# A change to a kernel

A Trainium2 kernel in raw Bass. Each change is traced through the code before it is run; then its result is given, and at the end why.

## The inputs

From the reference program:

~~~python
D_MODEL = 1024
BATCH = 1
SEQ = 256
DEPTH = 2
N_META = 16
D_MIX = D_MODEL
POOL_WIDTH = D_MIX // 4
POOL_WINDOWS = (2, 4, 8, 16)
POOL_GROUP = POOL_WIDTH // len(POOL_WINDOWS)
CONV_WIDTH = D_MIX // 4
CONV_K = 3
GLA_WIDTH = D_MIX // 2
GLA_HEADS = 4
GLA_DV = GLA_WIDTH // GLA_HEADS
GLA_DK = GLA_DV // 2
GLA_KW = GLA_HEADS * GLA_DK
GLA_GATE_RANK = 16
GLA_TAU = 16.0
GLA_CHUNK = 64
D_FF = 2816
FFN_RESID = 0.5
EPS = 1e-6
PROJ_SIZES = (POOL_WIDTH, CONV_WIDTH, CONV_WIDTH, CONV_WIDTH, GLA_KW, GLA_KW, GLA_WIDTH, GLA_GATE_RANK, GLA_WIDTH)
D_PROJ = sum(PROJ_SIZES)
kernel_name = 'hymba_pool_conv_gla_macaron_block'
_drawn_inputs = setup_inputs
def setup_inputs(seed: int = 0) -> dict:
    key = jax.random.key(seed)
    ks = jax.random.split(key, 22)
    f32 = jnp.float32
    nrm = lambda k, shape, s: jax.random.normal(k, shape, f32) * s
    gain = lambda k, shape: 1.0 + 0.02 * jax.random.normal(k, shape, f32)
    return {
        'x': nrm(ks[0], (BATCH, SEQ, D_MODEL), 1.0),
        'meta': nrm(ks[1], (N_META, D_MODEL), 1.0),
        'ffn1_pre': gain(ks[2], (DEPTH, D_MODEL)),
        'ffn1_post': gain(ks[3], (DEPTH, D_MODEL)),
        'ffn1_wg': nrm(ks[4], (DEPTH, D_MODEL, D_FF), D_MODEL ** -0.5),
        'ffn1_wu': nrm(ks[5], (DEPTH, D_MODEL, D_FF), D_MODEL ** -0.5),
        'ffn1_wd': nrm(ks[6], (DEPTH, D_FF, D_MODEL), D_FF ** -0.5),
        'mix_pre': gain(ks[7], (DEPTH, D_MODEL)),
        'mix_post': gain(ks[8], (DEPTH, D_MODEL)),
        'w_in': nrm(ks[9], (DEPTH, D_MODEL, D_PROJ), D_MODEL ** -0.5),
        'pool_w': nrm(ks[10], (DEPTH, len(POOL_WINDOWS), POOL_GROUP, POOL_GROUP), POOL_GROUP ** -0.5),
        'pool_scale': gain(ks[11], (DEPTH, POOL_WIDTH)),
        'conv_w': nrm(ks[12], (DEPTH, CONV_K, CONV_WIDTH), CONV_K ** -0.5),
        'gla_w2': nrm(ks[13], (DEPTH, GLA_GATE_RANK, GLA_KW), GLA_GATE_RANK ** -0.5),
        'gla_b2': nrm(ks[14], (DEPTH, GLA_KW), 0.01),
        'gla_norm': gain(ks[15], (DEPTH, GLA_WIDTH)),
        'w_out': nrm(ks[16], (DEPTH, D_MIX, D_MODEL), D_MIX ** -0.5),
        'ffn2_pre': gain(ks[17], (DEPTH, D_MODEL)),
        'ffn2_post': gain(ks[18], (DEPTH, D_MODEL)),
        'ffn2_wg': nrm(ks[19], (DEPTH, D_MODEL, D_FF), D_MODEL ** -0.5),
        'ffn2_wu': nrm(ks[20], (DEPTH, D_MODEL, D_FF), D_MODEL ** -0.5),
        'ffn2_wd': nrm(ks[21], (DEPTH, D_FF, D_MODEL), D_FF ** -0.5),
    }
def setup_inputs(seed=0):
    import zlib
    import numpy as np
    out = dict(_drawn_inputs(seed))
    spreads = {}
    factors = {'ffn1_post': 3.232,
     'mix_post': 2.691,
     'pool_scale': 12.181,
     'gla_b2': 8.0,
     'gla_norm': 13.593,
     'ffn2_pre': 4.072,
     'ffn2_post': 16.417}
    for name, (base, spread) in spreads.items():
        noise = np.random.default_rng([zlib.crc32(name.encode()), seed]).standard_normal(out[name].shape)
        drawn = base * np.exp(spread * noise) if base else spread * noise
        out[name] = __import__('jax').numpy.asarray(drawn.astype(out[name].dtype))
    for name, factor in factors.items():
        out[name] = (out[name] * factor).astype(out[name].dtype)
    return out
~~~

## The kernel

This version passes the check below. Parts that the changes do not touch are left out, as marked.

~~~python
from contextlib import ExitStack
import numpy as np
import concourse.bass as bass
from concourse import mybir
ALU = mybir.AluOpType
ACT = mybir.ActivationFunctionType
F32 = mybir.dt.float32
F32R = mybir.dt.float32r
I32 = mybir.dt.int32
U32 = mybir.dt.uint32
P = 128
NMETA = 16
D = 1024
KT = D // P
FF = 2816
FT = FF // P
GROUPS = FT // 2
HEADS = 4
EPS = 1e-6
RING = 4
UNIT = 2048
DOWN_K = (6, 6, 5, 5)
# ... lines 23 to 29 stand in the diff
OUT = {name: n + 1 for n, name in enumerate(("q", "k", "pool", "cb", "cc", "cu", "g0", "g1"))}
EVACS = len(OUT)
POOL_WINDOWS = (2, 4, 8, 16)
BASE = 4
LEVELS = (8, 16, 32)
MASKED = 1 + len(LEVELS)
TAILED = 3
# ... lines 37 to 51 left out
def trunk(nc, x, meta, ffn1_pre, ffn1_post, ffn1_wg, ffn1_wu, ffn1_wd, mix_pre, mix_post, w_in,
# ... lines 53 to 55 left out
    T = SEQ + NMETA
    DEPTH = w_in.shape[0]
# ... lines 58 to 60 left out
    u0 = 0
    for layer in range(DEPTH):
        for kind in ("ffn1", "mix", "ffn2"):
            last = layer == DEPTH - 1
            phases.append(dict(
                kind=kind, layer=layer, u0=u0, b=len(phases),
                f=2 * layer + (kind == "ffn2"),
                m=layer,
                t_in=NMETA if last and kind == "ffn2" else 0,
                t_out=NMETA if last and kind != "ffn1" else 0))
            u0 += MIX_UNITS if kind == "mix" else FFN_UNITS
# ... lines 72 to 77 left out
    with ctx:
        def sb(name, shape, dt=F32):
            return ctx.enter_context(nc.sbuf_tensor(name, shape, dt))
        def sem(name):
            return ctx.enter_context(nc.semaphore(name))
        h = sb("h", [P, KT, T])
        x_hi = sb("x_hi", [P, KT, T], F32R)
# ... lines 85 to 87 left out
        raw = sb("raw", [P, RING, UNIT])
        w_hi = sb("w_hi", [P, RING, UNIT], F32R)
        w_lo = sb("w_lo", [P, RING, UNIT], F32R)
        cst = sb("cst", [P, P + 2 * T + MASKED * 32])
        w_glow = sb("w_glow", [P, DEPTH * KT, NMETA])
        r_tok = sb("r_tok", [P, 3])
        ones = sb("ones", [P, T])
        par = sb("par", [P, P])
# ... lines 96 to 98 left out
        w2 = sb("w2", [NMETA, DEPTH, 256])
        wp = sb("wp", [P, DEPTH, 2, P])
        ident = cst[:, 0:P]
        inv_count = cst[:, P:P + 2 * T].rearrange("p (a t) -> p a t", a=2)
        sq_odd = sb("sq_odd", [P, 2, T])
        mean4 = sb("mean4", [P, T // 4])
        root4 = sb("root4", [P, T // 4])
        def mask(n, rows, cols):
            at = P + 2 * T + n * 32
            return cst[0:rows, at:at + cols].bitcast(U32)
# ... lines 109 to 115 left out
        def place(name, shape, dt=F32):
            n = 4 * int(np.prod(shape[1:]))
            t = nc.alloc_sbuf_tensor_at(name, shape, dt, offset=arena_at + laid[0])
            laid[0] += n
            assert laid[0] <= arena_bytes, (name, laid[0], arena_bytes)
            return t
        hid_hi = place("hid_hi", [P, FT, T], F32R)
        hid_lo = place("hid_lo", [P, FT, T], F32R)
        gate = place("gate", [P, 2, 2, T])
        up = place("up", [P, 2, 2, T])
# ... lines 126 to 132 stand in the diff
        k = place("k", [P, 2, T])
        v = place("v", [P, 4, T])
        b = place("b", [P, 2, T])
        la = place("la", [P, 2, T])
        lt = place("lt", [P, 2, T])
        dec = place("dec", [P, 2, 2, T])
        qd = place("qd", [P, 2, 2, T])
        kd = place("kd", [P, 2, 2, T])
        v_tok = place("v_tok", [P, 3, 512])
        s_all = place("s_all", [P, 2, HEADS, T])
        s_c = place("s_c", [P, 2, 4, 32])
        s_last = place("s_last", [TAIL, 2, 2, TAIL])
        g_out = place("g_out", [P, 4, T])
        c_cu = place("c_cu", [P, 2, T])
        yq_hi = place("yq_hi", [P, 4, T], F32R)
        yq_lo = place("yq_lo", [P, 4, T], F32R)
        mid = place("mid", [P, 2, T // BASE])
        z_pad = place("z_pad", [P, 2, 2 + T])
        glow = z_pad[0:NMETA, 0, 2:2 + T]
        y_tmp = sq_odd
# ... lines 153 to 161 left out
        ps = ctx.enter_context(nc.psum_tensor("ps", [P, 8, 512], F32))
        raw_in = [sem(f"raw_in{i}") for i in range(RING)]
        unit_hi = sem("unit_hi")
        unit_lo = sem("unit_lo")
        unit_used = sem("unit_used")
        ident_in = sem("ident_in")
        gain_in = sem("gain_in")
        par_in = sem("par_in")
# ... lines 170 to 175 stand in the diff
        zeroed = sem("zeroed")
        ones_set = sem("ones_set")
        ends_tr = sem("ends_tr")
        staged = [sem(f"staged{i}") for i in range(4)]
        par_ready = sem("par_ready")
        h_ready = sem("h_ready")
        xh_ready = sem("xh_ready")
# ... lines 183 to 199 left out
        hid_lo_ready = sem("hid_lo_ready")
# ... lines 201 to 235 left out
        glow_in = sem("glow_in")
        glow_ready = sem("glow_ready")
# ... lines 238 to 244 left out
        C = {}
        rows = [("ffn1_pre", ffn1_pre, KT), ("ffn1_post", ffn1_post, KT), ("mix_pre", mix_pre, KT),
# ... lines 247 to 249 left out
        n_rows = 0
        for name, _, per in rows:
            C[name] = (n_rows, per)
            n_rows += DEPTH * per
        n_first = DEPTH * rows[0][2]
        def col(name, layer, i):
            base, per = C[name]
            c = base + layer * per + i
            return par[:, c:c + 1]
        def load_rows(eng, name, src, per, landed):
            r0 = C[name][0]
# ... lines 261 to 264 left out
            eng.dma_start(par_rows[r0:r0 + DEPTH * per, :], by_tile).then_inc(landed, 16)
# ... lines 266 to 269 left out
        def squares(blk, pair):
            if phases[blk]["kind"] == "mix":
                return sq_odd if pair % 2 else sq_even
            return sq_all[:, 2 * pair:2 * pair + 2]
        def spread(ph_t0, n):
            w = (T - ph_t0) // 4
            src = ps[:, 4:8, 0:w]
            return src if n == 1 else src.unsqueeze(1).to_broadcast([P, n, 4, w])
        def last_of(ph, what):
            return ph["u0"] + what + 1 + RING
        UP_UNITS = 2 * GROUPS
        def job_bank(j):
            return 4 + 2 * (j % 2)
        @block.sync
        def _(sp):
            def load(slot, value, *copies):
                sp.wait_ge(unit_lo, value)
                for dst, src in copies:
                    sp.dma_start(dst, src).then_inc(raw_in[slot], 16)
# ... lines 289 to 295 stand in the diff
                        sp.dma_start(x_tok[:, tt, cols], x[0, tt * P:(tt + 1) * P, cols]).then_inc(x_in[half], 16)
                    if half:
                        sp.dma_start(dst[:, 0, ks], wg[:, ks, 0:256]).then_inc(raw_in[0], 16)
                    sp.dma_start(dst[:, 1, ks], wu[:, ks, 0:256]).then_inc(raw_in[0] if half else first_in, 16)
            def other_rows():
                for name, src, per in rows[1:]:
                    load_rows(sp, name, src, per, par_in)
            def constant_loads():
                sp.dma_start(cst[:, P:], consts[:, P:]).then_inc(masks_in, 16)
                sp.dma_start(w2[:, :, :], gla_w2.rearrange("l r n -> r l n")).then_inc(mix_in, 16)
                for l in range(DEPTH):
                    sp.dma_start(w_glow[:, l * KT:(l + 1) * KT, :],
                                 w_in[l].rearrange("(k p) n -> p k n", p=P)[:, :, C_GLOW:C_GLOW + NMETA])\
                      .then_inc(glow_in, 16)
                sp.wait_ge(zeroed, 1)
                for g in range(2):
                    sp.dma_start(wp[g * 64:g * 64 + 64, :, :, g * 64:g * 64 + 64].rearrange("c l a d -> c (l a) d"),
                                 pool_w.rearrange("l (a g) c d -> g c (l a) d", g=2)[g]).then_inc(mix_in, 16)
            for ph in phases:
                u0, layer = ph["u0"], ph["layer"]
                if ph["kind"] != "mix":
                    wg, wu, wd = weights(ph)
                    def up_unit(j, value, cols):
                        slot = (u0 + j) % RING
                        dst = raw[:, slot].rearrange("p (s k n) -> p s k n", s=2, k=4)
                        ks = slice(4 * (j % 2), 4 * (j % 2) + 4)
                        load(slot, value, (dst[:, 0], wg[:, ks, cols]), (dst[:, 1], wu[:, ks, cols]))
                    for j in range(2):
                        if j == 0 and u0 == 0:
# ... lines 325 to 336 stand in the diff
                            slot = (u0 + UP_UNITS + j) % RING
                            dst = raw[:, slot, 0:nk * 256].rearrange("p (k n) -> p k n", k=nk)
                            cols = bass.ds(i * 256, 256)
                            load(slot, i * 4 + (u0 + UP_UNITS + j + 1),
                                 (dst[:, 0:3], wd[:, k0:k0 + 3, cols]), (dst[:, 3:nk], wd[:, k0 + 3:k0 + nk, cols]))
                            k0 += nk
                else:
                    wi = w_in[layer].rearrange("(k p) n -> p k n", p=P)
                    wo = w_out[layer].rearrange("(k p) n -> p k n", p=P)
                    def block_unit(j, w, k0, nk, c0, n):
                        slot = (u0 + j) % RING
                        dst = raw[:, slot, 0:nk * n].rearrange("p (k n) -> p k n", k=nk)
                        half = nk // 2
                        load(slot, u0 + j + 1, (dst[:, 0:half], w[:, k0:k0 + half, c0:c0 + n]),
                             (dst[:, half:nk], w[:, k0 + half:k0 + nk, c0:c0 + n]))
                    block_unit(0, wi, 0, 4, C_QK, 512)
                    block_unit(1, wi, 4, 4, C_QK, 512)
                    for j, (_, c0) in enumerate(PROJ):
                        block_unit(2 + j, wi, 0, 8, c0, 256)
                    for j in range(4):
                        block_unit(10 + j, wo, 4 * (j % 2), 4, 512 * (j // 2), 512)
            for n, (half, tt) in enumerate(((0, 0), (0, 1), (1, 0), (1, 1))):
                cols = slice(half * 512, half * 512 + 512)
                sp.wait_ge(staged[n], 1)
                sp.dma_start(out[0, tt * P:(tt + 1) * P, cols], out_tok[:, tt, cols]).then_inc(done_out, 16)
            sp.wait_ge(done_out, 64)
        @block.scalar
        def _(act):
# ... lines 365 to 369 left out
            load_rows(act, *rows[0], gain_in)
# ... lines 371 to 374 left out
            def high(slot, n, arrived, free):
                act.wait_ge(raw_in[slot], arrived)
                act.wait_ge(unit_used, free)
                act.activation(w_hi[:, slot, 0:n], raw[:, slot, 0:n], ACT.Copy).then_inc(unit_hi, 1)
            def high_unit(u, n):
                high(u % RING, n, 32 * (u // RING + 1), u + 1)
            def split_h(bnd, gain, layer, t0):
                for kk in range(KT):
                    act.wait_ge(h_ready, 8 * bnd + kk + 1)
                    act.activation(x_hi[:, kk, t0:T], h[:, kk, t0:T], ACT.Copy,
                                   scale=col(gain, layer, kk)).then_inc(xh_ready, 1)
                    act.activation(f[:, kk, t0:T], h[:, kk, t0:T], ACT.Square).then_inc(sq_ready, 1)
            def pair_evac(blk, pair, bank, t0, sem_, count):
                src = ps[:, bank:bank + 2, 0:T - t0]
                mix = phases[blk]["kind"] == "mix"
                if pair < 3:
                    act.wait_ge(sem_, count)
                    if pair == 2 and mix:
                        act.wait_ge(sq_used, 2 * phases[blk]["m"] + 1)
                    dst = squares(blk, pair)
                    act.activation(dst[:, :, t0:T], src, ACT.Square).then_inc(sq_pair, 1)
                    act.activation(f[:, 2 * pair:2 * pair + 2, t0:T], src, ACT.Copy).then_inc(pair_out, 1)
# ... lines 397 to 404 left out
            def high_x(kk):
                act.wait_ge(h_ready, kk + 1)
                act.activation(x_hi[:, kk, :], h[:, kk, :], ACT.Copy, scale=col("ffn1_pre", 0, kk)).then_inc(xh_ready, 1)
            def first_high(half):
                tiles = lambda w: w[:, 0].rearrange("p (s n) -> p s n", s=2)[:, :, 512 * half:512 * half + 512]
                if half:
                    act.wait_ge(raw_in[0], 32)
                else:
                    act.wait_ge(first_in, 32)
# ... lines 414 to 440 stand in the diff
                    fi = ph["f"]
                    def group(parity, ua, i4, i32, idx, dst, first=False):
                        high(ua % RING, UNIT, i32 + 32 * (ua // RING + 1), i4 + (ua + 1))
                        if first:
                            load_table(ACT.Silu)
                        act.wait_ge(gate_ready, idx)
                        act.activation(gate[:, parity, :, t0:T], gate[:, parity, :, t0:T], ACT.Silu)\
                           .then_inc(silu_done, 1)
                        high((ua + 1) % RING, UNIT, i32 + 32 * ((ua + 1) // RING + 1), i4 + (ua + 2))
                        act.wait_ge(hid_mul, idx)
                        act.activation(dst, up[:, parity, :, t0:T], ACT.Copy).then_inc(hid_hi_ready, 1)
                    group(0, u0 + RING, 0, 0, GROUPS * fi + 1, hid_hi[:, 0:2, t0:T], first=True)
                    with act.Fori(0, GROUPS // 2) as i:
                        for g in (1, 2):
                            group(g % 2, u0 + 2 * g + RING, i * 4, i * 32, i * 2 + (GROUPS * fi + g + 1),
                                  hid_hi[:, bass.ds(i * 4 + 2 * g, 2), t0:T])
                    d0 = u0 + UP_UNITS
                    for pair in range(KT // 2):
                        last_pair = pair == KT // 2 - 1
                        if last_pair:
                            load_table(ACT.Sqrt)
                        for j in range(4):
                            u = d0 + 4 * pair + j + RING
                            if not last_pair:
                                high_unit(u, DOWN_K[j] * 256)
                            elif j < 3 and bnd < NB - 1:
                                high_unit(u, UNIT)
                        pair_evac(bnd, pair, 4 + 2 * (pair % 2), t0, unit_used, last_of(ph, UP_UNITS + 4 * pair + 3))
                else:
                    m, t1 = ph["m"], ph["t_out"]
                    def ahead(j):
                        high_unit(u0 + j, UNIT)
# ... lines 473 to 521 left out
                    act.activation(r_tok[:, 0:2].unsqueeze(2),
# ... lines 523 to 570 left out
                    for a in range(4):
                        act.wait_ge(y_ready, 6 * m + a + 3)
                        high_y(x_hi[:, 4 + a, :], y_head[:, a, :])
# ... lines 574 to 577 left out
                    for pair in range(2):
                        pair_evac(bnd, pair, 2 * pair, t1, unit_used, last_of(ph, 11))
# ... lines 580 to 587 left out
            for n, bank in enumerate((0, 2, 1)):
                act.wait_ge(ends_tr, 2 + KT + n + 1)
# ... lines 590 to 592 left out
        def _(v_):
            own = [0]
            def mark(ins):
                ins.then_inc(dve, 1)
                own[0] += 1
                return own[0]
            def low(slot, n, count):
                v_.wait_ge(unit_hi, count)
                v_.tensor_tensor(w_lo[:, slot, 0:n], raw[:, slot, 0:n], f32(w_hi[:, slot, 0:n]), ALU.subtract)\
                  .then_inc(unit_lo, 1)
            def low_unit(u, n):
                low(u % RING, n, u + 1)
            def tok(r, a, t0):
                return r[:, t0:T].unsqueeze(1).to_broadcast([P, a, T - t0])
            def new_h(bnd, post, pre, layer, layer_pre, t0, final):
                def low_x(kk):
                    v_.wait_ge(xh_ready, 8 * bnd + kk + 1)
                    v_.scalar_tensor_tensor(x_lo[:, kk, t0:T], h[:, kk, t0:T], col(pre, layer_pre, kk),
                                            f32(x_hi[:, kk, t0:T]), ALU.mult, ALU.subtract).then_inc(xl_ready, 1)
                c = {}
                def scale(kk, n):
# ... lines 614 to 616 left out
                    c[kk] = c[kk + n - 1] = mark(v_.tensor_tensor(fq, fq, spread(t0, n), ALU.mult))
                def add(kk):
                    v_.wait_ge(dve, c[kk])
                    v_.scalar_tensor_tensor(h[:, kk, t0:T], f[:, kk, t0:T], col(post, layer, kk),
                                            h[:, kk, t0:T], ALU.mult, ALU.add).then_inc(h_ready, 1)
# ... lines 622 to 628 left out
                if not final:
# ... lines 630 to 632 left out
                    if phases[bnd]["kind"] == "mix":
# ... lines 634 to 636 left out
                        for j in range(4):
                            rows_ = slice(32 * j, 32 * j + NMETA)
                            last = v_.tensor_tensor(glow[:, j * w4:(j + 1) * w4], ps[rows_, 5, 0:w4], root4[rows_, 0:w4],
                                                    ALU.mult)
                        last.then_inc(glow_out, 1)
            def invert(root, count, done, t0):
                w4 = (T - t0) // 4
                v_.wait_ge(root, count)
# ... lines 645 to 651 stand in the diff
                    last = v_.tensor_scalar(par[:, cs], par[:, cs], 0.5, None, ALU.mult)
                c = mark(last)
                v_.wait_ge(dve, c)
                v_.sem_inc(par_ready, 1)
            v_.memset(ones[:, :], 1.0).then_inc(ones_set, 1)
            v_.memset(eps[:, :], EPS).then_inc(eps_set, 1)
            for _ in range(RING):
                v_.sem_inc(unit_lo, 1)
            v_.sem_inc(up_evac, 1)
            v_.sem_inc(up_evac, 1)
            def first_low(half):
                tiles = lambda w: w[:, 0].rearrange("p (s n) -> p s n", s=2)[:, :, 512 * half:512 * half + 512]
                if half:
                    v_.wait_ge(unit_hi, 1)
                else:
                    v_.wait_ge(first_hi, 1)
                v_.tensor_tensor(tiles(w_lo), tiles(raw), f32(tiles(w_hi)), ALU.subtract)\
                  .then_inc(unit_lo if half else first_lo, 1)
            v_.wait_ge(ends_tr, 1)
            v_.tensor_copy(par[:, 0:n_first], ps[:, 7, T:T + n_first]).then_inc(par_ready, 1)
            def low_x(kk):
# ... lines 673 to 692 stand in the diff
                u0, layer, bnd, t0 = ph["u0"], ph["layer"], ph["b"], ph["t_in"]
                low_unit(u0 + 3, UNIT)
                if ph["kind"] != "mix":
                    fi = ph["f"]
                    def group(parity, ua, i4, idx, first=False):
                        low(ua % RING, UNIT, i4 + (ua + 1))
                        if first:
# ... lines 700 to 703 left out
                        v_.tensor_tensor(gate[:, parity, :, t0:T], ps[:, bank:bank + 2, 0:T - t0],
                                         tok(r_pre, 2, t0), ALU.mult).then_inc(gate_ready, 1)
                        v_.tensor_tensor(up[:, parity, :, t0:T], ps[:, bank + 2:bank + 4, 0:T - t0],
                                         tok(r_pre, 2, t0), ALU.mult).then_inc(up_evac, 1)
                        low((ua + 1) % RING, UNIT, i4 + (ua + 2))
                    group(0, u0 + RING, 0, GROUPS * fi + 1, first=True)
                    with v_.Fori(0, GROUPS // 2) as i:
# ... lines 711 to 722 stand in the diff
                            u = d0 + 4 * pair + j + RING
                            if not last_pair:
# ... lines 725 to 730 stand in the diff
                    def ahead(j):
                        low_unit(u0 + j, UNIT)
                    def by_block(x_, bs, n):
                        return x_[:, :, 0:n].rearrange("p a (n s) -> p a n s", s=bs)
                    def exponents(j):
                        if j >= 2:
                            v_.wait_ge(q_dec, JOBS * m + j - 1)
                            v_.wait_ge(k_dec, JOBS * m + j - 1)
                        d = dec[:, j % 2]
                        if j == 0:
                            bb = by_block(b, BASE, T)
                            c = mark(v_.tensor_tensor(mid[:, :, :], bb[:, :, :, 0], bb[:, :, :, BASE - 1], ALU.add))
                            v_.wait_ge(dve, c)
                            ref = mid[:, :, :].unsqueeze(3).to_broadcast([P, 2, T // BASE, BASE])
                            v_.scalar_tensor_tensor(by_block(d, BASE, T), ref, -0.5, bb, ALU.mult, ALU.add)\
                              .then_inc(dec_arg, 1)
                        elif j < JOBS - 1:
# ... lines 748 to 750 left out
                            ref = bb[:, :, :, hf - 1:hf].to_broadcast([P, 2, n // bs, hf])
# ... lines 752 to 754 left out
                        else:
                            ref = b[:, :, 2 * P - 1:2 * P]
                            v_.tensor_tensor(d[:, :, 0:2 * P], ref.to_broadcast([P, 2, 2 * P]), b[:, :, 0:2 * P],
                                             ALU.subtract)
                            v_.tensor_tensor(d[:, :, 2 * P:T], b[:, :, 2 * P:T], ref.to_broadcast([P, 2, TAIL]),
# ... lines 760 to 768 left out
                    def k_decay(j):
# ... lines 770 to 774 left out
                        v_.tensor_tensor(keys(kd[:, j % 2]), keys(k), keys(d), ALU.mult).then_inc(k_dec, 1)
                    def take_scores(j):
# ... lines 777 to 781 left out
                        last = v_.copy_predicated(
                            s_c[:, :, :, :], mask(j, P, 32).unsqueeze(1).unsqueeze(1).to_broadcast([P, 2, 4, 32]), src)
                        if j < TAILED:
                            last = v_.copy_predicated(
                                s_last[:, :, :, :],
                                mask(j, TAIL, TAIL).unsqueeze(1).unsqueeze(1).to_broadcast([TAIL, 2, 2, TAIL]),
                                ps[0:TAIL, bank:bank + 2, P:P + 2 * TAIL].rearrange("p r (a t) -> p r a t", a=2))
                        last.then_inc(cp_out, 1)
                    def low_y(n, kk, src):
                        v_.wait_ge(y_hi, 8 * m + n)
                        hi, lo = (yq_hi, yq_lo) if kk < 4 else (x_hi, x_lo)
                        v_.tensor_tensor(lo[:, kk, :], src, f32(hi[:, kk, :]), ALU.subtract).then_inc(y_lo, 1)
                    def out_of_psum(name, dst, bank, used, by=r_pre):
                        v_.wait_ge(unit_used, last_of(ph, used))
                        v_.tensor_tensor(dst, ps[:, bank:bank + 2, 0:T], tok(by, 2, 0), ALU.mult).then_inc(m_evac, 1)
# ... lines 797 to 802 left out
                    v_.scalar_tensor_tensor(q[:, :, :], ps[:, 0:2, 0:T], 0.125, tok(r_pre, 2, 0), ALU.mult, ALU.mult)\
# ... lines 804 to 807 left out
                    c = mark(v_.scalar_tensor_tensor(flat(la), flat(la), 0.0, flat(lt), ALU.min, ALU.subtract))
                    v_.wait_ge(dve, c)
                    for a in range(2):
                        c = mark(v_.tensor_tensor_scan(b[:, a, :], ones[:, 0:T], la[:, a, :], 0.0, ALU.mult, ALU.add))
# ... lines 812 to 844 left out
                    for a in range(2):
                        v_.wait_ge(y_hi, 8 * m + a + 1)
                        v_.scalar_tensor_tensor(yq_lo[:, a, :], ps[:, 2 + a, 0:T], col("pool_scale", layer, a),
                                                f32(yq_hi[:, a, :]), ALU.mult, ALU.subtract).then_inc(y_lo, 1)
                    v_.wait_ge(m_evac, EVACS * m + OUT["cc"])
                    v_.wait_ge(unit_used, last_of(ph, 7))
                    v_.tensor_tensor(z_pad[:, :, 2:2 + T], ps[:, 0:2, 0:T], c_cu[:, :, :], ALU.mult).then_inc(m_evac, 1)
# ... lines 852 to 861 left out
                    for a in range(2):
                        v_.wait_ge(dve, c - 1 + a)
                        v_.tensor_tensor(c_cu[:, a, :], c_cu[:, a, :], c_b[:, a, :], ALU.mult).then_inc(y_ready, 1)
# ... lines 865 to 882 left out
                    for a in range(4):
                        v_.tensor_tensor(y_head[:, a, :], y_head[:, a, :], ps[:, 4 + a, 0:T], ALU.mult).then_inc(y_ready, 1)
# ... lines 885 to 897 left out
            v_.wait_ge(ends_tr, 2 + KT + 4)
            v_.tensor_copy(out_tok[:, 1, 512:1024], ps[:, 3, :]).then_inc(staged[3], 1)
        @block.gpsimd
        def _(pool):
# ... lines 902 to 904 left out
            for ph in phases:
                bnd, t0 = ph["b"], ph["t_in"]
                if ph["kind"] != "mix":
                    fi = ph["f"]
                    def group(parity, idx, dst_hi, dst_lo):
                        pool.wait_ge(silu_done, idx)
                        pool.wait_ge(up_evac, idx + 2)
                        pool.tensor_tensor(up[:, parity, :, t0:T], gate[:, parity, :, t0:T],
                                           up[:, parity, :, t0:T], ALU.mult).then_inc(hid_mul, 1)
# ... lines 914 to 921 left out
                else:
# ... lines 923 to 969 left out
                    own(pool.tensor_tensor(y_tmp[lo_, 1, :], win_a[lo_, 1, now], inv_count[lo_, 1], ALU.mult))
                    own(pool.tensor_tensor(win_b[hi_, 1, now], win_a[hi_, 1, now], win_a[hi_, 1, back(8)], ALU.add))
                    own(pool.tensor_tensor(y_tmp[hi_, 1, :], win_b[hi_, 1, now], inv_count[hi_, 1], ALU.mult))
# ... lines 973 to 978 left out
        def _(pe):
# ... lines 980 to 983 left out
            def unit(slot, count, view, k_list, m_list, bank, xs, t0, k_first, k_last, high=None, low=None,
                     m_sets=None, after=None, before_last=None, at=-1, between=None):
                pe.wait_ge(unit_lo, count)
                xh, xl = xs
                m_sets = m_sets or [m_list]
                def low_part(kk, kg, ms_):
                    pe.wait_ge(*low(kg))
                    for mm in ms_:
                        last = pe.matmul(ps[:, bank + mm, 0:T - t0], view(w_hi, kk, mm), xl[:, kg, t0:T],
                                         start=False, stop=kg == k_last)
                    return last
                for n, ms_ in enumerate(m_sets):
                    for kk, kg in enumerate(k_list):
                        if before_last and n == len(m_sets) - 1 and kk == at % len(k_list):
                            before_last()
                        outs = [ps[:, bank + mm, 0:T - t0] for mm in ms_]
                        if high:
                            pe.wait_ge(*high(kg))
                        for o, mm in zip(outs, ms_):
                            if not high:
                                last = mm3(o, view(w_hi, kk, mm), view(w_lo, kk, mm), xh[:, kg, t0:T], xl[:, kg, t0:T],
                                           kg == k_first, kg == k_last)
                            else:
                                pe.matmul(o, view(w_hi, kk, mm), xh[:, kg, t0:T], start=kg == k_first, stop=False)
                                pe.matmul(o, view(w_lo, kk, mm), xh[:, kg, t0:T], start=False, stop=False)
                        if high and kk:
                            low_part(kk - 1, kg - 1, ms_)
                    if high:
                        last = low_part(kk, kg, ms_)
                    if after and n < len(m_sets) - 1 and after[n] is not None:
# ... lines 1014 to 1017 left out
            def up_view(slot):
                def view(w, kk, mm):
                    tiles = w[:, slot].rearrange("p (s k n) -> p s k n", s=2, k=4)
                    return tiles[:, mm // 2, kk, (mm % 2) * P:(mm % 2 + 1) * P]
                return view
            def k_view(slot, nk, n):
                def view(w, kk, mm):
                    return w[:, slot, 0:nk * n].rearrange("p (k n) -> p k n", k=nk)[:, kk, mm * P:(mm + 1) * P]
                return view
# ... lines 1027 to 1038 left out
            def sum_pair(blk, t0, pair):
                pe.wait_ge(sq_pair, 5 * blk + pair + 1)
                mix = phases[blk]["kind"] == "mix"
                if pair == 0 and mix:
                    pe.wait_ge(pair_out, 4 * blk + 2)
                for n in range(2):
                    last = add_tile(3, squares(blk, pair)[:, n], t0, pair == 0 and n == 0, False)
                if pair < 2 and mix:
# ... lines 1047 to 1052 left out
            def opening(ph, view_of, t0):
                u0, bnd = ph["u0"], ph["b"]
# ... lines 1055 to 1066 left out
                def with_low(j):
                    view = view_of((u0 + j) % RING)
                    for kk in range(4):
                        kg = 4 * j + kk
                        if ph["kind"] == "mix" and kg == 2:
                            spread_pre()
                        if ph["kind"] == "mix" and kg == 5:
                            decay_gate()
                        pe.wait_ge(xl_ready, 8 * bnd + kg + 1)
                        for mm in range(4):
# ... lines 1077 to 1105 stand in the diff
                last.then_inc(ss_pre, 1)
                if ph["kind"] == "mix":
                    pe.wait_ge(glow_ready, 1)
                    w4 = T // 4
                    for kk in range(KT):
                        for j in range(4):
                            last = pe.matmul(ps[32 * j:32 * j + NMETA, 5, 0:w4], w_glow[:, ph["layer"] * KT + kk, :],
                                             h[:, kk, j * w4:(j + 1) * w4], start=kk == 0, stop=kk == KT - 1)
                    last.then_inc(glow_mm, 1)
                if bnd:
                    with_low(0)
                    if ph["kind"] != "mix":
                        spread_pre()
                    with_low(1)
                else:
                    with_low(1)
                    spread_pre()
            def stay_warm(bank, products):
                for _ in range(products):
                    pe.matmul(ps[:, bank, 0:T], ones[:, 0:P], ones[:, :], start=True, stop=True)
            for _ in range(RING):
                pe.sem_inc(unit_used, 1)
            pe.wait_ge(ones_set, 1)
            stay_warm(0, WARM_START)
            pe.wait_ge(ident_in, 16)
# ... lines 1131 to 1148 stand in the diff
                xs = (x_hi, x_lo)
                if ph["kind"] != "mix":
                    fi = ph["f"]
                    def group(parity, ja, i4, idx):
                        pe.wait_ge(up_evac, idx)
                        for j in range(2):
                            u = u0 + ja + j
                            unit(u % RING, i4 + (u + 1 + RING), up_view(u % RING), range(4 * j, 4 * j + 4), range(4),
                                 4 * parity, xs, t0, 0, KT - 1)
# ... lines 1158 to 1165 stand in the diff
                    d0 = u0 + UP_UNITS
                    hid = (hid_hi, hid_lo)
                    pe.wait_ge(up_evac, GROUPS * fi + GROUPS + 1)
# ... lines 1169 to 1174 stand in the diff
                        for j, nk in enumerate(DOWN_K):
                            u = d0 + 4 * pair + j
                            kw = {}
                            if pair == 0:
                                kw = dict(high=hid_tile, low=hid_tile)
                            if pair == 3 and j == 3:
                                def all_sums():
# ... lines 1182 to 1185 left out
                            unit(u % RING, u + 1 + RING, k_view(u % RING, nk, 256), range(k0, k0 + nk), range(2),
                                 4 + 2 * (pair % 2), hid, t0, 0, FT - 1, **kw)
                            k0 += nk
                    sum_tile(bnd, t0, 1)
                    t_end = t0
                else:
# ... lines 1192 to 1194 left out
                    def part(name, bank, k0, k1):
                        u = u0 + 2 + names.index(name)
                        view = k_view(u % RING, 8, 256)
                        if k0 == 0:
                            pe.wait_ge(unit_lo, u + 1 + RING)
                        for kk in range(k0, k1):
                            for mm in range(2):
                                last = mm3(ps[:, bank + mm, 0:T], view(w_hi, kk, mm), view(w_lo, kk, mm), x_hi[:, kk, :],
# ... lines 1203 to 1211 left out
                    def job(j):
# ... lines 1213 to 1215 left out
                        def score(s0, rows, r, at, a, s, t):
                            h_ = slice(64 * r, 64 * r + 64)
                            n = t.stop - t.start
                            return pe.matmul(ps[s0:s0 + rows, bank + r, at:at + n], kd[h_, j % 2, a, s], qd[h_, j % 2, a, t],
# ... lines 1220 to 1251 left out
                    for hh in range(HEADS):
                        for ch in range(2):
                            pe.transpose(ps[:, ch, hh * P:(hh + 1) * P], v[:, hh, ch * P:(ch + 1) * P], ident)
                        pe.matmul(ps[0:TAIL, 6, hh * P:(hh + 1) * P], v[:, hh, 2 * P:T], ident, start=True, stop=True)
                    for ch in range(2):
                        pe.transpose(ps[:, 7, ch * P:(ch + 1) * P], r_pre[:, ch * P:(ch + 1) * P], ident)
                    pe.matmul(ps[0:TAIL, 7, 2 * P:3 * P], r_pre[:, 2 * P:T], ident, start=True, stop=True)\
# ... lines 1259 to 1320 left out
                    y_waits = dict(high=lambda kg: (y_hi, 8 * m + kg + 1), low=lambda kg: (y_lo, 8 * m + kg + 1))
# ... lines 1322 to 1335 left out
            for half in range(2):
                for tt in range(2):
                    for kk in range(4 * half, 4 * half + 4):
                        pe.wait_ge(h_ready, 8 * NB + kk + 1)
                        last = pe.transpose(ps[:, 2 * tt + half, (kk % 4) * P:(kk % 4 + 1) * P],
                                            h[:, kk, NMETA + tt * P:NMETA + (tt + 1) * P], ident)
                    last.then_inc(ends_tr, 1)
# ... lines 1343 to 1357 left out
~~~

## The check

Each version is built for the chip and then run in the instruction-level simulator with its race detector on. The run must end, and the outputs must be finite and agree with the reference within bounds. A version can fail by a data race, a semaphore race, a deadlock, NaN or inf, wrong values, a read of memory that it has not written, or a refusal by the build. The simulator fills memory that was never written with NaN and refuses most reads of bytes that still belong to an earlier tile.

## Change 1, to the kernel above

~~~diff
--- before.py
+++ after.py
@@ -23,7 +23,7 @@
 LOG_DECAY_MIN = -50.0
 MIX_UNITS = 14
 TAU = 16.0
-WARM_START, WARM_BOUNDARY = 6, 3
+WARM_START, WARM_BOUNDARY = 4, 3
 C_QK = 1024
 C_GLOW = 2048
 PROJ = (("v0", 1536), ("v1", 1792), ("pool", 0), ("cb", 256), ("cc", 512), ("cu", 768), ("g0", 2064), ("g1", 2320))
@@ -126,7 +126,7 @@
         laid[0] = 0
         x_tok = place("x_tok", [P, 2, D])
         meta_tok = place("meta_tok", [NMETA, D])
-        par_rows = place("par_rows", [P, P])
+        par_rows = sq_odd[:, 0, 0:P]
         out_tok = place("out_tok", [P, 2, D])
         laid[0] = 0
         q = place("q", [P, 2, T])
@@ -170,6 +170,7 @@
         masks_in = sem("masks_in")
         mix_in = sem("mix_in")
         x_in = [sem(f"x_in{i}") for i in range(2)]
+        meta_in = sem("meta_in")
         first_in = sem("first_in")
         first_hi = sem("first_hi")
         first_lo = sem("first_lo")
@@ -289,7 +290,7 @@
             def first_unit():
                 wg, wu, _ = weights(phases[0])
                 dst = raw[:, 0].rearrange("p (s k n) -> p s k n", s=2, k=4)
-                sp.dma_start(meta_tok[:, :], meta).then_inc(x_in[0], 16)
+                sp.dma_start(meta_tok[:, :], meta).then_inc(meta_in, 16)
                 for half in range(2):
                     cols, ks = slice(half * 512, half * 512 + 512), slice(2 * half, 2 * half + 2)
                     for tt in range(2):
@@ -325,12 +326,12 @@
                             first_unit()
                         else:
                             up_unit(j, u0 + j + 1, slice(0, 256))
-                        if j == 1 and u0 == 0:
-                            other_rows()
-                            constant_loads()
                     with sp.Fori(0, GROUPS // 2) as i:
                         for j in range(4):
                             up_unit(2 + j, i * 4 + (u0 + 2 + j + 1), bass.ds(i * 512 + 256 + 256 * (j // 2), 256))
+                    if u0 == 0:
+                        other_rows()
+                        constant_loads()
                     with sp.Fori(0, KT // 2) as i:
                         k0 = 0
                         for j, nk in enumerate(DOWN_K):
@@ -414,27 +415,30 @@
                 act.activation(tiles(w_hi), tiles(raw), ACT.Copy).then_inc(unit_hi if half else first_hi, 1)
             first_high(0)
             act.wait_ge(par_ready, 1)
-            for kk in range(4):
-                high_x(kk)
+            high_x(0)
+            high_x(1)
             first_high(1)
+            high_x(2)
+            high_x(3)
+            high_unit(1, UNIT)
             for kk in range(4, KT):
                 high_x(kk)
-            high_unit(1, UNIT)
             for kk in range(KT):
                 act.activation(f[:, kk, :], h[:, kk, :], ACT.Square).then_inc(sq_ready, 1)
+            high_unit(2, UNIT)
             act.wait_ge(eps_set, 1)
             load_table(ACT.Sqrt)
+            high_unit(3, UNIT)
             for ph in phases:
                 u0, layer, bnd, t0 = ph["u0"], ph["layer"], ph["b"], ph["t_in"]
                 if bnd:
                     split_h(bnd, {"ffn1": "ffn1_pre", "mix": "mix_pre", "ffn2": "ffn2_pre"}[ph["kind"]], layer, t0)
-                else:
-                    high_unit(u0 + 2, UNIT)
                 w4 = (T - t0) // 4
                 act.wait_ge(ss_pre, bnd + 1)
                 act.activation(mean4[:, 0:w4], ps[:, 4, 0:w4], ACT.Sqrt, bias=eps[:, :],
                                scale=1.0 / D).then_inc(pre_root, 1)
-                high_unit(u0 + 3, UNIT)
+                if bnd:
+                    high_unit(u0 + 3, UNIT)
                 act.wait_ge(pre_bc, bnd + 1)
                 act.activation(quarters(r_pre, t0), spread(t0, 1), ACT.Copy).then_inc(r_pre_out, 1)
                 if ph["kind"] != "mix":
@@ -645,7 +649,7 @@
                 v_.reciprocal(root4[:, 0:w4], mean4[:, 0:w4]).then_inc(done, 1)
             def other_parameters():
                 v_.wait_ge(ends_tr, 1 + KT + 1)
-                c = mark(v_.tensor_copy(par[:, n_first:n_rows], ps[:, 6, T + n_first:T + n_rows]))
+                c = mark(v_.tensor_copy(par[:, n_first:n_rows], ps[:, 2, n_first:n_rows]))
                 v_.wait_ge(dve, c)
                 for name in ("ffn1_post", "ffn2_post"):
                     cs = slice(C[name][0], C[name][0] + DEPTH * KT)
@@ -673,20 +677,24 @@
                 v_.wait_ge(xh_ready, kk + 1)
                 v_.scalar_tensor_tensor(x_lo[:, kk, :], h[:, kk, :], col("ffn1_pre", 0, kk),
                                         f32(x_hi[:, kk, :]), ALU.mult, ALU.subtract).then_inc(xl_ready, 1)
-            for kk in range(KT):
+            def first_h(kk):
                 v_.wait_ge(ends_tr, kk + 2)
                 v_.tensor_copy(h[:, kk, :], ps[:, kk, 0:T]).then_inc(h_ready, 1)
-                if kk == 3:
-                    first_low(0)
+            first_h(0)
+            first_h(1)
+            first_low(0)
+            first_h(2)
+            first_h(3)
             first_low(1)
             for kk in range(4):
                 low_x(kk)
+            for kk in range(4, KT):
+                first_h(kk)
             low_unit(1, UNIT)
             for kk in range(4, KT):
                 low_x(kk)
-            other_parameters()
+            low_unit(2, UNIT)
             invert(pre_root, 1, pre_inv, 0)
-            low_unit(2, UNIT)
             POST = {"ffn1": "ffn1_post", "mix": "mix_post", "ffn2": "ffn2_post"}
             PRE = {"ffn1": "ffn1_pre", "mix": "mix_pre", "ffn2": "ffn2_pre"}
             for ph in phases:
@@ -711,12 +719,6 @@
                         for g in (1, 2):
                             group(g % 2, u0 + 2 * g + RING, i * 4, i * 2 + (GROUPS * fi + g + 1))
                     d0 = u0 + UP_UNITS
-                    if bnd == 0:
-                        v_.wait_ge(glow_in, 16 * DEPTH)
-                        c0 = C["mix_pre"][0]
-                        v_.tensor_tensor(w_glow[:, :, :], w_glow[:, :, :],
-                                         par[:, c0:c0 + DEPTH * KT].unsqueeze(2).to_broadcast([P, DEPTH * KT, NMETA]),
-                                         ALU.mult).then_inc(glow_ready, 1)
                     for pair in range(KT // 2):
                         last_pair = pair == KT // 2 - 1
                         for j in range(4):
@@ -725,6 +727,13 @@
                                 low_unit(u, DOWN_K[j] * 256)
                             elif j < 3 and bnd < NB - 1:
                                 low_unit(u, UNIT)
+                        if bnd == 0 and pair == 1:
+                            other_parameters()
+                            v_.wait_ge(glow_in, 16 * DEPTH)
+                            c0 = C["mix_pre"][0]
+                            v_.tensor_tensor(w_glow[:, :, :], w_glow[:, :, :],
+                                             par[:, c0:c0 + DEPTH * KT].unsqueeze(2).to_broadcast([P, DEPTH * KT, NMETA]),
+                                             ALU.mult).then_inc(glow_ready, 1)
                     t_end = t0
                 else:
                     m, t_end = ph["m"], ph["t_out"]
@@ -1077,29 +1086,42 @@
                             last = pe.matmul(ps[:, mm, 0:T - t0], view(w_hi, kk, mm), x_lo[:, kg, t0:T],
                                              start=False, stop=kg == KT - 1)
                     last.then_inc(unit_used, 1)
-                for j in range(2):
+                def first_units():
+                    def products(w, j, k_list):
+                        view = view_of(j)
+                        for kk in k_list:
+                            kg = 4 * j + kk
+                            pe.wait_ge(xh_ready, kg + 1)
+                            for mm in range(4):
+                                pe.matmul(ps[:, mm, 0:T], view(w, kk, mm), x_hi[:, kg, :],
+                                          start=kg == 0 and w is w_hi, stop=False)
+                    pe.wait_ge(first_hi, 1)
+                    products(w_hi, 0, (0, 1))
+                    first_tiles(4)
+                    pe.wait_ge(first_lo, 1)
+                    products(w_lo, 0, (0, 1))
+                    pe.wait_ge(unit_hi, 1)
+                    products(w_hi, 0, (2, 3))
+                    pe.wait_ge(unit_lo, 1 + RING)
+                    products(w_lo, 0, (2, 3))
+                    with_low(0)
+                    pe.wait_ge(unit_hi, 2)
+                    products(w_hi, 1, range(4))
+                    pe.wait_ge(unit_lo, 2 + RING)
+                    products(w_lo, 1, range(4))
+                if bnd == 0:
+                    first_units()
+                for j in range(2 if bnd else 0):
                     slot = (u0 + j) % RING
                     view = view_of(slot)
-                    if bnd or j:
-                        pe.wait_ge(unit_lo, u0 + j + 1 + RING)
+                    pe.wait_ge(unit_lo, u0 + j + 1 + RING)
                     for kk in range(4):
                         kg = 4 * j + kk
-                        if bnd == 0 and kg == 0:
-                            pe.wait_ge(first_lo, 1)
-                        if bnd == 0 and kg == 2:
-                            pe.wait_ge(unit_lo, 1 + RING)
                         pe.wait_ge(xh_ready, 8 * bnd + kg + 1)
                         for mm in range(4):
                             o = ps[:, mm, 0:T - t0]
                             pe.matmul(o, view(w_hi, kk, mm), x_hi[:, kg, t0:T], start=kg == 0, stop=False)
                             pe.matmul(o, view(w_lo, kk, mm), x_hi[:, kg, t0:T], start=False, stop=False)
-                    if bnd == 0 and j == 0:
-                        with_low(0)
-                if bnd == 0:
-                    pe.wait_ge(par_in, 16 * (len(rows) - 1))
-                    pe.wait_ge(h_ready, KT)
-                    pe.transpose(ps[:, 6, T:T + n_rows], par_rows[0:n_rows, :], ident[0:n_rows, 0:n_rows])\
-                      .then_inc(ends_tr, 1)
                 pe.wait_ge(sq_ready, 8 * bnd + 8)
                 for kk in range(KT):
                     last = add_tile(4, f[:, kk], t0, kk == 0, kk == KT - 1)
@@ -1131,18 +1153,19 @@
             pe.wait_ge(gain_in, 16)
             pe.transpose(ps[:, 7, T:T + n_first], par_rows[0:n_first, :], ident[0:n_first, 0:n_first])\
               .then_inc(ends_tr, 1)
+            pe.wait_ge(meta_in, 16)
             for kk in range(KT):
-                if kk == 0:
-                    pe.wait_ge(x_in[0], 48)
-                if kk == 4:
-                    pe.wait_ge(x_in[1], 32)
                 if kk == KT - 1:
                     pe.wait_ge(par_ready, 1)
                 pe.transpose(ps[:, kk, 0:NMETA], meta_tok[:, kk * P:(kk + 1) * P], ident[0:NMETA, 0:NMETA])
-                for tt in range(2):
-                    last = pe.transpose(ps[:, kk, NMETA + tt * P:NMETA + (tt + 1) * P],
-                                        x_tok[:, tt, kk * P:(kk + 1) * P], ident)
-                last.then_inc(ends_tr, 1)
+            def first_tiles(k0):
+                pe.wait_ge(x_in[k0 // 4], 32)
+                for kk in range(k0, k0 + 4):
+                    for tt in range(2):
+                        last = pe.transpose(ps[:, kk, NMETA + tt * P:NMETA + (tt + 1) * P],
+                                            x_tok[:, tt, kk * P:(kk + 1) * P], ident)
+                    last.then_inc(ends_tr, 1)
+            first_tiles(0)
             pe.wait_ge(h_ready, 4)
             for ph in phases:
                 u0, layer, bnd, t0 = ph["u0"], ph["layer"], ph["b"], ph["t_in"]
@@ -1158,8 +1181,6 @@
                     pe.wait_ge(up_evac, GROUPS * fi + 1)
                     opening(ph, up_view, t0)
                     pe.wait_ge(r_pre_out, bnd + 1)
-                    if bnd == 0:
-                        pe.wait_ge(par_ready, 2)
                     with pe.Fori(0, GROUPS // 2) as i:
                         for g in (1, 2):
                             group(g % 2, 2 * g, i * 4, i * 2 + (GROUPS * fi + g + 1))
@@ -1169,6 +1190,10 @@
                     def hid_tile(kg):
                         return (hid_lo_ready, GROUPS * fi + kg // 2 + 1 + 2)
                     for pair in range(KT // 2):
+                        if pair == 2 and bnd == 0:
+                            pe.wait_ge(par_in, 16 * (len(rows) - 1))
+                            pe.transpose(ps[:, 2, 0:n_rows], par_rows[0:n_rows, :], ident[0:n_rows, 0:n_rows])\
+                              .then_inc(ends_tr, 1)
                         if pair >= 2:
                             pe.wait_ge(pair_out, 4 * bnd + pair - 1)
                         k0 = 0
~~~

### Trace

1. Hunks in order.
- `WARM_START` goes from 6 to 4.
- `par_rows` becomes a view of `sq_odd`, and `out_tok` moves down 512 bytes in the arena.
- A new semaphore `meta_in` takes the meta load.
- SP moves `other_rows` and `constant_loads` behind the up-unit loop of phase 0.
- ACT reorders `high_x`, `first_high` and units 1 to 3.
- `other_parameters` reads bank 2 columns `n_first:n_rows` instead of bank 6.
- DVE reorders `first_h`, `first_low`, `low_x`, `low_unit(1)` and `low_unit(2)`.
- DVE moves the parameters and the `w_glow` product behind down pair 1.
- PE gets `first_units`, loses the parameter transpose in `opening`, splits the tile transposes, drops the `par_ready` 2 wait, and transposes parameters at down pair 2.

2. Storage of `par_rows`. `sq_odd` is [P,2,272] fp32, defined above the `place` calls; `[:, 0, 0:P]` gives 128 columns. Rows by the input shapes: six gains at 16 rows make 96, pool_scale 4, conv_w 12, gla_b2 4, gla_norm 8, so 124 of 128. Was it moved for a reason? In the old place it shared bytes with `hid_hi`, which is written by the time the late loads land; the new place avoids that. The printed writers of `sq_odd` are the mix square of an odd pair and `y_tmp` in the pool part, both in phase 1 or later. In phase 0 `squares` returns `sq_all`, whose definition is left out; no printed line puts it on `sq_odd`.

3. First transposes. PE waits `gain_in` 16 and writes bank 7 columns 272 to 287, making `ends_tr` 1. `meta_in` 16 is met by one DMA. Meta columns 0:16 go to banks 0 to 7, and bank 7 is touched only after `par_ready` 1, so after DVE's copy out of it. `first_tiles(0)` waits `x_in[0]` 32, which is now exactly the two x DMAs, and raises `ends_tr` to 5. `first_h(kk)` waits `kk + 2`, values 2 to 5. PE then waits `h_ready` 4 before products enter banks 0 to 3, which closes the bank conflict there.

4. Can PE's `h_ready` 4 deadlock, since `first_low(0)` now sits between `first_h(1)` and `first_h(2)`? That call waits `first_hi` 1; ACT's `first_high(0)` waits only `first_in` 32, two DMAs. No cycle.

5. `first_units`. `products(w_hi, 0, (0, 1))` waits `first_hi` 1 and `xh_ready` 1, 2. ACT issues `high_x(0)` and `high_x(1)` before `first_high(1)`, on `h_ready` 1, 2. `first_tiles(4)` waits `x_in[1]` 32 and writes banks 4 to 7, where only PE's meta columns and the already copied gain columns lie. These are different banks from the open groups in 0 to 3, so the clear of written-bits that the Trainium skill's PSUM page describes for a whole bank does not reach them.

6. Weight bytes read there. Half 0 is columns 0:512 of each 1024, hence k 0 and 1, under `first_hi` and `first_lo`. k 2 and 3 wait `unit_hi` 1 and `unit_lo` 5 (four initial plus `first_low(1)`). Unit 1 waits `unit_hi` 2 and `unit_lo` 6. `start` is true only at kg 0 with `w_hi`, once per bank 0 to 3. Each kg receives hi·hi, lo·hi and, in `with_low`, hi·lo; the last has `stop` at kg 7. All three products are present once. `unit_used` reaches 5 in `with_low(0)` and 6 in `with_low(1)`, as `high` for units 4 and 5 needs.

7. ACT and DVE loops against each other. ACT: first_high(0), x0, x1, first_high(1), x2, x3, unit 1, x4 to x7, squares, unit 2, table, unit 3. `unit_hi` thus becomes 1, 2, 3, 4 in unit order. DVE: after `first_low(1)` on `unit_hi` 1 come low_x 0 to 3 on `xh_ready` 1 to 4, then `first_h(4..7)` on `ends_tr` 6 to 9. PE gives those after needing only `xh_ready` 2. `low_unit(1)` waits `unit_hi` 2, which ACT gives before x4. `low_unit(2)` waits 3, after squares that need `h_ready` 8, already given. ACT's units 2 and 3 need SP loads at `unit_lo` 3 and 4, met by the initial four, and `unit_used` 3 and 4, also initial. Only then comes the root, which feeds `invert`. The chain runs forward only.

8. Removed wait `h_ready` KT. It protected bank 6 before the parameter transpose, which has moved; bank 4 is still written by `add_tile(4, ...)`. The remaining `sq_ready` 8 follows ACT's `high_x(7)`, which waits `h_ready` 8; so DVE has emptied banks 4 to 7. The Square instructions read `h` behind the same waits.

9. Removed `par_ready` 2 wait before group 1, banks 4 to 7. It guarded bank 6, no longer read. Bank 4's spread read is covered by `r_pre_out`.

10. `high_unit(u0 + 3)` under `if bnd`: phase 0 did unit 3 beforehand; DVE's `low_unit(u0 + 3)` waits `unit_hi` 4. Counts agree.

11. SP. Up loads end with unit 21 at `unit_lo` 22, reached when unit 17 is split. Then rows and constants load; the only wait is `zeroed`, whose setter is left out in the pool prologue. Down loads follow. Could DVE's `glow_in` wait starve SP? The glow loads come before every down load, so no. Gain rows 0:16 and the rest land on distinct partitions.

12. Transpose into bank 2 at pair 2. The last group, 10, has parity 0 and uses banks 0 to 3. The printed `up_evac` wait is 12, which covers only group 9 with its two initial counts. Is bank 2 then still being read? Pair 0 passes `hid_tile` up to kg 21, value 13, the last hidden tile; that tile needs `hid_mul`, which waits `up_evac` idx + 2 = 13 for group 10. Bank 2 is empty. Pairs use banks 4 to 7 and sums bank 3, so bank 2 is free.

13. DVE after pair 1 waits `ends_tr` 10: 1 + 8 + 1, correct. Its last low there is unit d0+11, whose high needs unit d0+7 consumed; PE then reaches the transpose without any later DVE work. DVE reads bank 2 while PE is in 4 and 5. Pair 3 needs lows issued after `other_parameters`, so no later PE write to bank 2 can overtake that read. `par_ready` becomes 2 as before.

14. Late parameters: `ffn1_post` is used in `new_h` after them on DVE; `mix_pre` by ACT after `h_ready` 9 onward; `w_glow` by PE after `glow_ready`. The final `ends_tr` values 2 + KT + n + 1 still fit. `sq_odd` is rewritten only downstream of DVE's wait on `ends_tr` 10. `x_tok` is last read in `first_tiles(4)`, long before `hid_hi` is written through group 0.

15. Weighing: no fault was found. The riskiest access is the parameter transpose into bank 2 at pair 2, closed by the `hid_tile` wait of 13 in pair 0. Remaining doubt lies in the hidden placement of `sq_all`. The forecast is a pass.

Verdict before the run: it passes the check (chance of passing: 88 in 100).

### Result

The version passed the check. It also gave the right result on a Trainium2 chip.

## Why change 1 passed

A near version failed with a data race:

~~~text
RaceCondition: Single-core race (core 0)
WRITE(par_rows_56) without proper synchronization with prior op READ(hid_hi_50) which is Pool instruction #18, but this WRITE is only synchronized with Pool instructions through #17. The current op is SDMA packets on HWDGE queue of SP (qSPDynamicHW) engines 0,1,2,3,4,5,6,7,8,9,10,11,12,13,14,15 (#50 on engine 0).
Prior Instruction I-2721 :  PL TensorTensor out=[dt.float32r@hid_lo_51_set:R[Pool_tmp_2732][[5984, 128], [1, 544]]] in=[dt.float32@up_53_set+544:[[1088, 128], [1, 544]], dt.float32@hid_hi_50_set:R[Pool_tmp_2730][[5984, 128], [1, 544]]] op=AluOpType.subtract  update:S[hid_lo_ready]++1
[cut]
~~~

From that version to this one:

~~~diff
--- before.py
+++ after.py
@@ -127,5 +127,5 @@
         x_tok = place("x_tok", [P, 2, D])
         meta_tok = place("meta_tok", [NMETA, D])
-        par_rows = place("par_rows", [P, P])
+        par_rows = sq_odd[:, 0, 0:P]
         out_tok = place("out_tok", [P, 2, D])
         laid[0] = 0
~~~

The riskiest place is where the late parameter loads land. SP now issues `other_rows()` after the up-unit loop of phase 0, whose last load waits `unit_lo` 22, that is, unit 17 split. Group 6 splits unit 17, so by then group 5's `hid_hi` tiles are already copied.

In the near version `par_rows` stayed in the arena behind `x_tok` (8192 bytes) and `meta_tok` (4096). Bytes 12288 to 12799 lie inside `hid_hi` tile 11 (1088 bytes per tile), written by group 5. The message names that pair: WRITE(par_rows_56) on SP's queue against a Pool `subtract` reading `hid_hi`, #18, with order only through #17; most likely these are group 5's subtract and multiply. Ordering alone would still have left parameters over live hidden values (not run).

`par_rows = sq_odd[:, 0, 0:P]` removes the overlap. The printed writers of `sq_odd` come in mix phases, downstream of DVE's `ends_tr` wait of 10, after PE has read the rows. In the kernel before change 1 the arena place was safe because the loads came before the loop and PE transposed them in `opening`, ahead of group 5.

The deciding rule comes from message and code: a DMA write into shared bytes needs a wait covering their last reader when that reader is a compute instruction of another engine.

The new bank 2 transpose is kept by the `hid_tile` wait of 13.

The trace in hindsight. The forecast was right. Step 2 decided it: it named the `hid_hi` overlap as the reason for the move, which the near version's message confirms. Step 12 closed the other real risk, bank 2: 21 // 2 + 1 + 2 = 13, and Pool's wait for group 10 is 11 + 2 = 13. 

Step 4's "`first_in` 32, two DMAs" rests partly on left-out lines: only one such DMA is printed. Step 2's row total of 124 follows from the input shapes, since part of the `rows` list is left out. Step 11 left the setter of `zeroed` open and steps 2 and 15 the place of `sq_all`; the pass settles both for the simulator, and the chip run gave the right result.

To carry over. When a load into an overlaid buffer is moved later, compute which bytes of the other overlay it now meets, and check that the load's last wait covers their last reader and that their values are no longer needed.
